# A change to a kernel

A Trainium2 kernel in raw Bass. Each change is traced through the code before it is run; then its result is given, and at the end why.

## The inputs

From the reference program:

~~~python
D_MODEL = 1024
BATCH = 1
SEQ = 128
DEPTH = 2
DEC_BATCH = 1
DEC_SEQ = 128
PAST_LEN = 128
GRID_W = 64
N_BRANCH = 4
BR_W = D_MODEL // N_BRANCH
MLA_HEADS = 4
MLA_NOPE = 64
MLA_ROPE = 32
MLA_QK = MLA_NOPE + MLA_ROPE
MLA_V = BR_W // MLA_HEADS
MLA_Q_LORA = 256
MLA_KV_LORA = 128
SC_W = BR_W
SC_K = 3
NA_HEADS = 4
NA_HD = BR_W // NA_HEADS
NA_W = NA_HEADS * NA_HD
NA_WIN_R = 8
NA_WIN_C = 16
CF_W = BR_W
CF_K = 31
D_FF = 3584
N_EXPERTS = 8
TOP_K = 2
D_FF_E = 3584
N_DENSE = (DEPTH + 1) // 2
N_MOE = DEPTH // 2
ROPE_THETA = 10000.0
EPS = 1e-6
Q_BLOCK = 128
DENSE_SWEEP_KEYS = 2048
_S1 = MLA_Q_LORA
_S2 = _S1 + MLA_KV_LORA + MLA_ROPE
_S3 = _S2 + 3 * SC_W
_S4 = _S3 + 3 * NA_W
_S5 = _S4 + 2 * CF_W
IN_COLS = _S5 + N_BRANCH * D_MODEL
IN_SPLITS = (_S1, _S2, _S3, _S4, _S5)
kernel_name = 'hybrid_diffusion_mla_natten_conv_step'
~~~

The reference program's inputs, by name, type and shape:

~~~text
x_prompt: float32 [1, 128, 1024]
x_sample: float32 [1, 128, 1024]
cache_mla_ckv: float32 [1, 2, 128, 128]
cache_mla_kpe: float32 [1, 2, 128, 32]
cache_na_k: float32 [1, 2, 128, 4, 64]
cache_na_v: float32 [1, 2, 128, 4, 64]
c: float32 [1, 1024]
c_ctx: float32 [1024]
w_ada: float32 [2, 1024, 6144]
b_ada: float32 [2, 6144]
g_norm1: float32 [2, 1024]
w_in: float32 [2, 1024, 6560]
g_qa: float32 [2, 256]
w_uq: float32 [2, 256, 384]
g_kva: float32 [2, 128]
w_ukv: float32 [2, 128, 512]
g_mla_q: float32 [2, 96]
g_mla_k: float32 [2, 96]
sc_w: float32 [2, 3, 256]
g_na_q: float32 [2, 64]
g_na_k: float32 [2, 64]
na_rpb: float32 [2, 4, 15, 31]
cf_w: float32 [2, 31, 256]
cf_b: float32 [2, 256]
cf_ln_g: float32 [2, 256]
cf_ln_b: float32 [2, 256]
w_br: float32 [2, 4, 256, 1024]
w_o: float32 [2, 1024, 1024]
g_norm2: float32 [2, 1024]
w_ff_gate: float32 [1, 1024, 3584]
w_ff_up: float32 [1, 1024, 3584]
w_ff_down: float32 [1, 3584, 1024]
w_router: float32 [1, 1024, 8]
w_e_gate: float32 [1, 8, 1024, 3584]
w_e_up: float32 [1, 8, 1024, 3584]
w_e_down: float32 [1, 8, 3584, 1024]
~~~

## The kernel

This version passes the check below. Parts that the changes do not touch are left out, as marked.

~~~python
import concourse.bass as bass
from concourse import mybir
from contextlib import ExitStack
F32 = mybir.dt.float32
F32R = mybir.dt.float32r
I32 = mybir.dt.int32
ALU = mybir.AluOpType
ACT = mybir.ActivationFunctionType
AX = mybir.AxisListType
P = 128
D = 1024
KT = D // P
TOK = 128
NT = 2 * TOK
DEPTH = 2
GRID_W = 64
# ... lines 17 to 22 left out
DFF = 3584
CHUNKS = DFF // 512
NEXP = 8
STRIP = 32
ITEM_STRIPS = (4, 2, 3, 3, 3, 2, 3, 2)
ITEM_RANK = (0, 7, 1, 2, 3, 6, 4, 5)
FIXED = NEXP - 1
# ... lines 30 to 32 left out
TURNED_STRIPS = 3
OVER = 512 // (STRIP * min(ITEM_STRIPS) + 1)
ITEMS = NEXP + OVER
VIRT = NEXP * (1 + LEVELS)
THREES = sum(1 for _n in ITEM_STRIPS[:FIXED] if _n == 3)
OTHERS = FIXED - THREES
# ... lines 39 to 45 left out
def strips_before(i):
    return strips_of(i - 1) if isinstance(i, int) else TURNED_STRIPS
# ... lines 48 to 61 left out
M_TOK, M_SC, M_CF, M_GATE, M_BR, M_O, M_HALVES = 0, 5, 8, 10, 26, 30, 34
def ffn_order():
    order = []
    for c in range(CHUNKS):
        order += [("gate", c), ("up", c)]
        if c:
            order.append(("down", c - 1))
    order.append(("down", CHUNKS - 1))
    return order
FFN = ffn_order()
# ... lines 72 to 88 stand in the diff
ADA_LEAD = (0, 2, 1, 3)
ADA_FIRST = len(ADA_LEAD)
ADA_MIX = {6: 4, 22: 5, 24: 6, 26: 7, 28: 8, 30: 9}
ADA_FF = {0: [(0, 10), (0, 11)]}
for _n, (_k, _c) in enumerate([("gate", 1), ("gate", 2), ("down", 0), ("gate", 3), ("down", 1), ("gate", 4),
                               ("down", 2), ("gate", 5), ("down", 3), ("gate", 6)]):
    ADA_FF[2 * FFN.index((_k, _c))] = [(1, _n)]
ADA_MIX1 = [(1, 10), (1, 11)]
ADA_BANK = (7, 4, 5, 6, 7, 7, 4, 7, 4, 7, 4, 5) \
    + tuple(1 if FFN[n // 2][0] == "gate" else 0 for n in sorted(ADA_FF)[1:]) + (4, 5)
# ... lines 99 to 108 left out
        for kind, i, n in MIXER:
# ... lines 110 to 124 left out
ADA_UNIT = []
MIX, FF = [[], []], []
for _s, (_kind, _l, _i, _n) in enumerate(SLOTS):
# ... lines 128 to 141 left out
def merged_at(h):
    first = 2 * (h - M_BR) - 2
# ... lines 144 to 147 left out
def build(nc, x_prompt, x_sample, cache_mla_ckv, cache_mla_kpe, cache_na_k, cache_na_v, c, c_ctx,
# ... lines 149 to 152 left out
    with ExitStack() as ctx:
# ... lines 154 to 158 left out
        big = sb("big", [P, 8192])
# ... lines 160 to 195 left out
        ps = ctx.enter_context(nc.psum_tensor("ps", [P, 8, 512], F32))
# ... lines 197 to 201 left out
        sq = big[:, 0:2048].rearrange("p (k t) -> p k t", k=KT)
        hF = big[:, 2048:4096].rearrange("p (k t) -> p k t", k=KT)
        xtok = big[:, 0:2048].rearrange("p (g d) -> p g d", g=2)
        rstd = big[:, 4096:4352]
        gates = big[:, :].rearrange("p (n j t) -> p n j t", n=4, j=8)
        bc = big[:, 6144:7168].rearrange("p (b t) -> p b t", b=4)
        cf = big[:, 7168:8192].rearrange("p (b t) -> p b t", b=4)
        ff_act = big[:, 0:1024].rearrange("p (b n) -> p b n", b=2)
# ... lines 210 to 217 stand in the diff
        sel = big[:, 3072:3328].rearrange("p (t s) -> p t s", t=2)
        selg = big[:, 3328:3584].rearrange("p (t s) -> p t s", t=2)
        selT = big[:, 3584:3840]
        arow = qk[:, 0:1024].rearrange("p (a n) -> p a n", a=2)
        mid_row = big[:, 2048:2560]
# ... lines 223 to 226 left out
        Pr = qk[:, 0:1536].rearrange("p (s h d) -> p s h d", s=3, h=HEADS)
        QTf = QT[:, :, :, :].rearrange("p g h t -> p (g h t)")
        KTf = KTt[:, :, :, :].rearrange("p s h t -> p (s h t)")
        qaT = QTf[:, 0:512].rearrange("p (a t) -> p a t", a=2)
# ... lines 231 to 236 stand in the diff
        kpc = small[:, 128:160]
        nakc = KV[:, 1, 0:256]
        navc = KV[:, 1, 256:512]
        ropet = big[:, 1024:1536].rearrange("p (a n) -> p a n", a=8)
        hank = KV[:, 2, :].rearrange("p (h k) -> p h k", h=HEADS)
        na_sq = big[:, 0:1024].rearrange("p (g d) -> p g d", g=2)
        ln_sq = QTf[:, 0:512]
        ln_sd = QTf[:, 512:768]
        wr = qk[:, 0:64].rearrange("p (k e) -> p k e", k=KT)
# ... lines 246 to 258 left out
        both = qk[:, 528:528 + 2 * VIRT].rearrange("p (t e) -> p t e", t=2)
# ... lines 260 to 262 left out
        before = big[:, 2048:2048 + 64 * LEVELS * LEVELS].rearrange("p (a e) -> p a e", a=8 * LEVELS)
        rconsts = qk[:, 1030:1030 + K_COLS - K_KEPT]
        ohk = qk[:, 1400:1400 + ITEMS * VIRT].rearrange("p (k e) -> p k e", k=ITEMS)
        wide = QTf[:, 0:2 * ITEMS * VIRT].rearrange("p (t k e) -> p t k e", t=2, k=ITEMS)
# ... lines 267 to 282 left out
        (stats_in, squared, qa_normed, na_ready, hank_in, bias_turned, bias_kept, latent_turned, latent_kept,
         qkv_done, qkv_kept, qk_ready, heads_turned, heads_kept, scores_done, max_done, exp_done,
         probs_turned, probs_kept, o_done, o_scaled, o_turned, o_hi, o_lo, b_ready, b_hi, b_lo, cf_used,
         conv_v, conv_ready, ln_sum, ln_sq_done, ln_sqsum, ln_ms, ln_sdone, ln_z, ln_th, ln_o, d_hi, d_lo,
         stored) = map(sem, (
             "stats_in squared qa_normed na_ready hank_in bias_turned bias_kept latent_turned latent_kept "
             "qkv_done qkv_kept qk_ready heads_turned heads_kept scores_done max_done exp_done "
# ... lines 290 to 300 stand in the diff
        def cols(w, l, a, n):
            return w[l, :, a:a + n].rearrange("(k p) n -> p k n", p=P)
        def slot_parts(kind, l, i):
            if kind == "ada":
                return (8, 512), cols(w_ada, l, 512 * i, 512)
            if kind == "tok":
                return (8, 416), cols(w_in, l, C_QA, 416)
            if kind == "na_qk":
                return (8, 512), cols(w_in, l, C_NA, 512)
            if kind == "na_v":
                return (8, 256), cols(w_in, l, C_NA + 512, 256)
            if kind == "sc":
                return (8, 256 if i else 512), cols(w_in, l, C_SC + 512 * i, 256 if i else 512)
            if kind == "cf":
                return (8, 512), cols(w_in, l, C_CF, 512)
# ... lines 316 to 326 left out
        def piece(H, c_):
# ... lines 328 to 330 left out
            width = {"tok": 416, "na_v": 256, "down": 1024}.get(kind, 256 if kind == "sc" and i else 512)
            depth = 4 if kind == "down" else 8
            whole = raw[:, s % RAW, 0:depth * width].rearrange("p (k n) -> p k n", k=depth)
            n = 2 * h + c_
            if kind == "down":
                k, w, part = 1, 1024, whole[:, n:n + 1, :]
            elif kind in ("tok", "na_qk"):
                k, w, part = 2, width, whole[:, 2 * n:2 * n + 2, :]
            else:
                k, w, part = 8, P, whole[:, :, P * n:P * n + P]
# ... lines 341 to 347 stand in the diff
        def ada_row(a):
            return mid_row if a == ADA_FIRST else arow[:, a % 2, :]
        def vector_bank(m):
            return (1, 2, 5, 6)[m]
# ... lines 352 to 355 left out
        def _(sp):
            sp.dma_start(consts[:, :], shape_consts[:, 0:K_KEPT]).then_inc(consts_in, 16)
            sp.dma_start(vrow[0:8, :], c_ctx.rearrange("(k p) -> k p", p=P)).then_inc(cond_in, 16)
            sp.dma_start(vrow[8:16, :], c[0].rearrange("(k p) -> k p", p=P)).then_inc(cond_in, 16)
            for s, (kind, l, i, n) in enumerate(SLOTS):
                (k, w), src = slot_parts(kind, l, i)
                if s >= RAW and SLOTS[s - RAW][0] == "ada":
                    sp.wait_ge(ada_used, ADA_SLOT.index(s - RAW) + 1)
                elif s >= RAW:
                    sp.wait_ge(lo_piece, 2 * (FIRST_HALF[s - RAW] + SLOTS[s - RAW][3]))
                dst = raw[:, s % RAW, 0:k * w].rearrange("p (k n) -> p k n", k=k)
                sp.dma_start(dst, src).then_inc(raw_landed[s % RAW], 16)
                if s == 0:
                    sp.dma_start(xtok[:, 0, :], x_prompt[0]).then_inc(x_in, 16)
# ... lines 370 to 383 stand in the diff
                        prior = LOADS * i + j - E_SLOTS
                        given_back(prior % LOADS, prior // LOADS)
                    elif j < RAW:
                        s = len(SLOTS) - RAW + j
                        sp.wait_ge(lo_piece, 2 * (FIRST_HALF[s] + SLOTS[s][3]))
                    elif j == RAW:
                        sp.wait_ge(piece_used, 2 * HALVES)
                    elif j == RAW + 4:
# ... lines 392 to 398 stand in the diff
            n_items = sp.value_load(itab[0:1, 0:1], min_val=NEXP, max_val=ITEMS)
            for i in range(1, FIXED):
                item_loads(sp.value_load(itab[0:1, i + 1:i + 2], min_val=0, max_val=NEXP - 1), i)
            with sp.Fori(FIXED, n_items) as i:
                e = sp.value_load(itab[0:1, bass.ds(i + 1, 1)], min_val=0, max_val=NEXP - 1)
                item_loads(e, i)
            for r in range(4):
                half = slice(512 * (r // 2), 512 * (r // 2) + 512)
                sp.wait_ge(out_ready, r + 1)
                sp.dma_start((y_prompt, y_sample)[r % 2][0, :, half], acc[:, r % 2, half]).then_inc(y_stored, 16)
            sp.wait_ge(y_stored, 64)
            sp.wait_ge(stored, 64 * DEPTH)
        @block.gpsimd
        def _(pool):
# ... lines 413 to 417 left out
            def load_vectors(l):
                for src, at, n in ((g_norm1[l], V_N1, 8), (g_norm2[l], V_N2, 8), (g_qa[l], V_QA, 2),
                                   (cf_b[l], V_CFB, 2), (cf_ln_g[l], V_LNG, 2), (cf_ln_b[l], V_LNB, 2)):
                    pool.dma_start(vrow[at:at + n, :], src.rearrange("(k p) -> k p", p=P)).then_inc(vrow_in, 16)
# ... lines 422 to 428 left out
            for l in range(DEPTH):
# ... lines 430 to 433 left out
                for dst, src in ((wuq[:, :, :], w_uq[l].rearrange("(k p) n -> p k n", p=P)),
# ... lines 435 to 440 left out
                    pool.dma_start(dst, src).then_inc(small_in, 16)
                pool.dma_start(ckc, cache_mla_ckv[0, l]).then_inc(cache_in, 16)
                pool.dma_start(kpc, cache_mla_kpe[0, l]).then_inc(cache_in, 16)
                for rq in range(2):
                    for rk in range(2):
                        src = bass.AP(na_rpb.tensor, l * 1860 + (rk - rq + 7) * 31 + 15 - (GRID_W - 1),
# ... lines 447 to 487 left out
        def _(act):
# ... lines 489 to 527 left out
            def squares(dst, src, kept):
                act.wait_ge(drained, kept)
                act.activation(dst, src, ACT.Square).then_inc(squared, 1)
            def keep_heads(u, d, first):
                act.wait_ge(heads_turned, 2 * u + (1 if first else 2))
# ... lines 533 to 539 left out
                else:
                    act.activation(KTf[0:d, 1024:1536], ps[0:d, 4, :], ACT.Copy).then_inc(heads_kept, 1)
            def exps(u, scale):
                act.wait_ge(max_done, u + 1)
                for s in range(3):
                    for h in range(HEADS):
                        b = HEADS * s + h
                        src = sbias[:, TOK * h:TOK * h + TOK] if u % 2 and s == 1 else \
# ... lines 548 to 642 left out
            def ff_task(hh):
                kind, ch = FFN[hh // 2]
                q = hh % 2
                if kind == "gate":
                    act.wait_ge(piece_used, 2 * (FF[hh] + 1))
                    if ch:
                        act.wait_ge(ff_hid_done, 2 * ch - 1 + q)
                    act.activation(ff_act[:, q, :], ps[:, q, :], ACT.Silu).then_inc(ff_act_done, 1)
                if kind == "up":
                    act.wait_ge(ff_hid_done, 2 * ch + q + 1)
                    if ch >= 2:
                        act.wait_ge(piece_used, ff_used("down", ch - 2))
                    a = 4 * (ch % 2) + 2 * q
                    act.activation(flat2(br_hi[:, a:a + 2, :]), ff_hid[:, q, :], ACT.Copy)\
                        .then_inc(ff_hi, 1)
                if hh == FFN_HALVES - 1:
                    for p in range(4):
                        act.wait_ge(ff_read, p + 1)
# ... lines 661 to 701 left out
            for n, b in enumerate(RES_BANKS):
                t, half = res_part(n)
                dst = gate2[t] if n >= 4 else acc[:, t, :]
                act.wait_ge(res_turned, n + 1)
                act.activation(dst[:, 512 * half:512 * half + 512], ps[:, b, :], ACT.Copy).then_inc(res_kept, 1)
            act.wait_ge(hF_done, 16)
            for n, b in enumerate((0, 2, 1, 3)):
                act.wait_ge(h2_turned, n + 1)
                half = slice(64 * (b % 2), 64 * (b % 2) + 64)
                act.activation(h2tok[:, b // 2, :].rearrange("t (k q) -> t q k", k=KT)[:, half, :],
                               ps[:, 4 + b, :].rearrange("t (q k) -> t q k", k=KT), ACT.Copy)\
                    .then_inc(h2_kept, 1)
            act.wait_ge(mask_done, 1)
            act.activation(tq[:, 4:6], tq[:, 4:6], ACT.Exp).then_inc(pair_exp, 1)
            def keep_gathered(n, S):
                act.wait_ge(xe_t, n)
                act.activation(xe[:, :, 0:STRIP * S].rearrange("p (b k) s -> p b k s", b=2),
                               ps[:, B_SIDE:B_SIDE + 2, 0:4 * STRIP * S].rearrange("p b (k s) -> p b k s", k=4),
                               ACT.Copy).then_inc(xe_kept, 1)
            def moved(dst, to, n, src):
                return act.activation(dst[to:to + n, :], src, ACT.Copy)
# ... lines 723 to 755 stand in the diff
                    act.activation(y_tok[0:rows, 512:1024], ps[0:rows, B_Y + 1, :], ACT.Copy).then_inc(y_kept, 1)
                else:
                    if S == 3:
                        for t in range(3):
                            ins = moved(y_part, STRIP * t, STRIP, ps[rows:P, Y_PARTS[t], :])
                        ins.then_inc(y_parted, 1)
                    else:
                        act.activation(y_tok[0:rows, 512:1024], ps[rows:P, B_Y + 1, :], ACT.Copy)\
                            .then_inc(y_kept, 1)
            keep_gathered(1, strips_of(0))
            for i in range(FIXED):
# ... lines 767 to 772 left out
        def _(dve):
# ... lines 774 to 900 left out
            def rope(l):
# ... lines 902 to 905 left out
                parts = []
# ... lines 907 to 936 left out
            def softmax_max(u, scale):
# ... lines 938 to 946 left out
                for s in range(3):
                    src = sbias if u % 2 and s == 1 else ps[:, 5 + s, :]
# ... lines 949 to 972 left out
            def tap(l, pad, taps, row, k, tile):
                src = pad[:, tile, :, k:k + TOK]
# ... lines 975 to 1099 left out
            def ff_task(hh):
                kind, ch = FFN[hh // 2]
                q = hh % 2
                if kind == "up":
                    n = 2 * ch + q + 1
                    dve.wait_ge(ff_act_done, n)
                    dve.wait_ge(piece_used, 2 * (FF[hh] + 1))
                    if ch:
                        dve.wait_ge(ff_hi, n - 2)
                    tt(ff_hid[:, q, :], ff_act[:, q, :], ps[:, 2 + q, :], ALU.mult).then_inc(ff_hid_done, 1)
                    dve.wait_ge(ff_hi, n)
                    a = 4 * (ch % 2) + 2 * q
                    tt(br_lo[:, a:a + 2, :].rearrange("p a b -> p (a b)"), ff_hid[:, q, :],
                       br_hi[:, a:a + 2, :].bitcast(F32).rearrange("p a b -> p (a b)"), ALU.subtract)\
                        .then_inc(ff_lo, 1)
                if hh == FFN_HALVES - 1:
                    for j in range(KT):
                        if j == KT - 2:
                            dve.wait_ge(piece_used, ff_used("down", CHUNKS - 1))
                        elif j % 2 == 0:
                            dve.wait_ge(ff_sum, j // 2 + 1)
# ... lines 1121 to 1125 left out
                        if j % 2:
                            ins.then_inc(ff_read, 1)
# ... lines 1128 to 1156 left out
            dve.wait_ge(lg_done, 1)
# ... lines 1158 to 1173 left out
            def slots_of(dst, src, q, S, done):
                rows = STRIP * S
# ... lines 1176 to 1178 left out
                ins.then_inc(done, 1)
# ... lines 1180 to 1191 left out
            dve.wait_ge(counted, 1)
            link(dve.tensor_copy(counts, ps[:, 3, 16:24]))
            def staged_select(n, src, S):
                dve.tensor_copy(stage, src).then_inc(staged, 1)
# ... lines 1196 to 1238 left out
            for q in range(3):
# ... lines 1240 to 1247 left out
                    for m in range(1, LEVELS):
                        link(ts(both[:, :, NEXP * (m + 1):NEXP * (m + 2)], both[:, :, NEXP * m:NEXP * (m + 1)],
                                -float(OVER_CAP), None, ALU.add))
                for t in range(2):
                    ins = tt(wide[:, t, :, :], ohk, both[:, t, :].unsqueeze(1).to_broadcast([P, ITEMS, VIRT]),
# ... lines 1253 to 1263 stand in the diff
                    tt(part, gated, part, ALU.add).then_inc(done, 1)
            def four(a):
                return a.rearrange("r (q k) -> r q k", k=4)
# ... lines 1267 to 1286 stand in the diff
                        select(i + 1, more)
                if S == 3:
                    dve.wait_ge(y_parted, u + 1)
                    tt(y_tok[0:rows, 512:1024], ps[0:rows, B_Y + 1, :], y_part[0:rows, :], ALU.add)\
                        .then_inc(y_kept, 1)
            dve.wait_ge(res_kept, 8)
            for i in range(FIXED):
                experts(i, threes_before(i), strips_of(i + 1))
            n_items = dve.value_load(itab[0:1, 0:1], min_val=NEXP, max_val=ITEMS)
# ... lines 1296 to 1302 stand in the diff
            def mm3(out, a_hi, a_lo, b_hi, b_lo, start, stop, shared=False):
                mm(out, a_hi, b_hi, start=start, stop=False, skip_group_check=shared)
                mm(out, a_hi, b_lo, start=False, stop=False, skip_group_check=shared)
                return mm(out, a_lo, b_hi, start=False, stop=stop, skip_group_check=shared)
            def turn(out, x):
                return pe.transpose(out, x, ident[0:x.shape[0], 0:x.shape[0]])
            def tok(g):
                return slice(TOK * g, TOK * g + TOK)
            pe.wait_ge(consts_in, 16)
            pe.wait_ge(cond_in, 32)
            turn(ps[:, 7, 0:16], vrow[0:16, :]).then_inc(cond_turned, 1)
# ... lines 1314 to 1321 left out
            def turn_vectors(m):
# ... lines 1323 to 1327 left out
                turn(ps[:, vector_bank(m), 0:n], brow if m == 1 else vrow[0:n, :]).then_inc(v_turned, 1)
# ... lines 1329 to 1333 left out
            def ada(a):
                s = ADA_SLOT[a]
                bank = ada_bank(a)
# ... lines 1337 to 1347 left out
                elif a >= 22:
                    pe.wait_ge(ff_read, 4)
                elif a >= 12:
                    kind, ch = FFN[sorted(ADA_FF)[a - 11] // 2]
                    pe.wait_ge(ff_act_done, 2 * ch if kind == "gate" else 2 * ch + 4)
# ... lines 1353 to 1425 left out
            def attention_step(l, h):
# ... lines 1427 to 1453 left out
                if h == 5:
                    pe.wait_ge(qkv_kept, 5 * l + 4)
                    mm(ps[:, 4, :], ckvT[:, 256:384], wukv[:, :], start=True, stop=True).then_inc(qkv_done, 1)
# ... lines 1457 to 1499 left out
            def mixer_half(l, h):
# ... lines 1501 to 1513 left out
                for c_ in range(2):
                    pe.wait_ge(lo_piece, 2 * H + c_ + 1)
                    _, wh, wl = piece(H, c_)
                    if kind in ("tok", "na_qk"):
                        for g in range(2):
                            bank, n = (2 + g, 512) if kind == "na_qk" else (g, 416)
# ... lines 1520 to 1540 left out
                    else:
                        bank = h - M_O if kind == "out" else h % 4
# ... lines 1543 to 1551 left out
            def ff(hh):
                kind, ch = FFN[hh // 2]
                q = hh % 2
                if kind == "down":
                    pe.wait_ge(ff_lo, 2 * ch + q + 1)
                    pe.wait_ge(mod_kept, 12)
                elif ch:
                    pe.wait_ge(ff_hid_done if kind == "up" else ff_act_done, 2 * ch - 1 + q)
                if kind == "gate":
                    done = [ADA_UNIT.index(u) for n in ADA_FF if 0 < n < hh for u in ADA_FF[n]]
                    if done:
                        pe.wait_ge(mod_kept, max(done) + 1)
                for c_ in range(2):
                    pe.wait_ge(lo_piece, 2 * FF[hh] + c_ + 1)
                    _, wh, wl = piece(FF[hh], c_)
                    if kind == "down":
                        x = 4 * (ch % 2) + 2 * q + c_
                        first, last = (ch, q, c_) == (0, 0, 0), (ch, q, c_) == (CHUNKS - 1, 1, 1)
                        for j in range(KT):
# ... lines 1571 to 1573 left out
                            if last and j in (1, 3, 5):
                                ins.then_inc(ff_sum, 1)
                    else:
                        bank = 2 * (kind == "up") + q
# ... lines 1578 to 1616 left out
            for n, b in enumerate(RES_BANKS):
                t, half = res_part(n)
# ... lines 1619 to 1628 left out
            for p in range(4):
# ... lines 1630 to 1634 left out
                if p == 3:
                    ins.then_inc(lg_done, 1)
                if p % 2 == 0:
                    pe.wait_ge(res_kept, 4 if p == 0 else 8)
                for g in range(2):
                    for k in (2 * p, 2 * p + 1):
                        ins = turn(ps[:, 4 + 2 * g + k // 4, P * (k % 4):P * (k % 4) + P], hF[:, k, tok(g)])
                    if p % 2:
                        ins.then_inc(h2_turned, 1)
# ... lines 1644 to 1646 left out
            mm(ps[:, 1, 8:16], ones[:, :], mask[:, 0, :], start=False, stop=True).then_inc(pos_done, 1)
            mm(ps[:, 3, 16:24], ones[:, :], mask[:, 0, :], start=True, stop=False)
            mm(ps[:, 3, 16:24], ones[:, :], mask[:, 1, :], start=False, stop=True).then_inc(counted, 1)
            pe.wait_ge(h2_kept, 4)
            def gather(n, S, turned):
                rows = STRIP * S
                pe.wait_ge(sel_done, n)
                for k in range(KT):
                    for t in range(2):
                        ins = mm(ps[:, B_SIDE + k // 4, rows * (k % 4):rows * (k % 4) + rows],
                                 h2tok[:, t, P * k:P * k + P], sel[:, t, 0:rows], start=(t == 0), stop=(t == 1))
                ins.then_inc(xe_t, 1)
                pe.wait_ge(selg_done, n)
                for t in range(2):
                    ins = turn(ps[0:STRIP * turned, B_LAST, TOK * t:TOK * t + TOK], selg[:, t, 0:STRIP * turned])
                ins.then_inc(selT_t, 1)
            def strip(bank, t):
                return ps[STRIP * t:STRIP * t + STRIP, bank, :]
            def landed(kind, ch, i, u):
                j, w = e_load(kind, ch, i)
                place = e_place(j, i)
                if isinstance(i, int):
                    pe.wait_ge(e_landed[place], 16 * ((LOADS * i + j) // E_SLOTS + 1))
                else:
                    fixed = len(range(place, LOADS * FIXED, E_SLOTS))
# ... lines 1672 to 1716 stand in the diff
                wd = landed("down", ch, i, u)
                first, last = ch == 0, ch == CHUNKS - 1
                def hidden(k, t):
                    return hidT[:, ch % 2, k, STRIP * t:STRIP * t + STRIP]
                def half(k, n):
                    return wd[:, k, 512 * n:512 * n + 512]
                if first and (not isinstance(i, int) or i):
                    pe.wait_ge(item_added, i * 4)
                rounds = 2 * S
                for r in range(rounds):
                    if r == rounds - (1 if S == 2 else 2) and not last:
                        turn_hidden(S, ch + 1, i)
                    if S == 2:
                        for t in range(4):
                            ins = mm(strip(B_Y + t // 2, t), hidden(r, t % 2), half(r, t // 2), start=first and r == 0,
                                     stop=last and r == 3)
                        continue
                    n, k = divmod(r, 4)
                    for t in range(S):
                        ins = mm(strip(B_Y + n, t), hidden(k, t), half(k, n), start=first and k == 0,
                                 stop=last and k == (1 if n and S == 3 else 3))
                    if S == 3:
                        t, k = divmod(r, 2)
# ... lines 1740 to 1768 stand in the diff
                experts(i, threes_before(i), strips_of(i + 1))
            n_items = pe.value_load(itab[0:1, 0:1], min_val=NEXP, max_val=ITEMS)
            with pe.Fori(THREES, n_items - OTHERS) as u:
                experts(u + OTHERS, u, OVER_STRIPS)
            last = pe.value_load(itab[0:1, 1 + ITEMS:2 + ITEMS], min_val=NEXP - 1, max_val=ITEMS - 1)
            scatter(last, TURNED_STRIPS)
_INS = ['x_prompt', 'x_sample', 'cache_mla_ckv', 'cache_mla_kpe', 'cache_na_k', 'cache_na_v', 'c', 'c_ctx',
        'w_ada', 'b_ada', 'g_norm1', 'w_in', 'g_qa', 'w_uq', 'g_kva', 'w_ukv', 'g_mla_q', 'g_mla_k', 'sc_w',
        'g_na_q', 'g_na_k', 'na_rpb', 'cf_w', 'cf_b', 'cf_ln_g', 'cf_ln_b', 'w_br', 'w_o', 'g_norm2',
        'w_ff_gate', 'w_ff_up', 'w_ff_down', 'w_router', 'w_e_gate', 'w_e_up', 'w_e_down']
# ... lines 1779 to 1804 left out
def kernel(**inputs):
# ... lines 1806 to 1811 left out
    for name in _INS + ["shape_consts"]:
        a = shape_constants() if name == "shape_consts" else _np.ascontiguousarray(inputs[name])
        arrays[f"in_{name}_dram"] = a
        args.append(nc.dram_tensor(f"in_{name}_dram", a.shape, _mybir.dt.from_np(a.dtype), kind="ExternalInput").ap())
    for i, shape in enumerate(_OUTS):
        dt = _mybir.dt.from_np(_np.dtype("float32"))
        args.append(nc.dram_tensor(f"out_{i}_dram", shape, dt, kind="ExternalOutput").ap())
# ... lines 1819 to 1821 left out
~~~

## The check

Each version is built for the chip and then run in the instruction-level simulator with its race detector on. The run must end, and the outputs must be finite and agree with the reference within bounds. A version can fail by a data race, a semaphore race, a deadlock, NaN or inf, wrong values, a read of memory that it has not written, or a refusal by the build. The simulator fills memory that was never written with NaN and refuses most reads of bytes that still belong to an earlier tile.

## Change 1, to the kernel above

~~~diff
--- before.py
+++ after.py
@@ -72,17 +72,23 @@
 FFN_HALVES = 2 * len(FFN)
 E_SLOTS = 9
 LOOP_SLOTS = 7
-E_LOADS = [("up", 0), ("gate", 0)]
-for _c in range(1, CHUNKS):
-    E_LOADS += [("up", _c), ("gate", _c), ("down", _c - 1)]
-E_LOADS.append(("down", CHUNKS - 1))
+PAIRS = CHUNKS // 2
+STEPS = 2 * PAIRS + 1
+E_LOADS = [(_kind, _q) for _q in range(2) for _kind in ("up", "gate")]
+for _q in range(2, STEPS):
+    E_LOADS += [("up", _q), ("gate", _q), ("down", _q - 2)]
+E_LOADS += [("down", STEPS - 2), ("down", STEPS - 1)]
 LOADS = len(E_LOADS)
+def short_bank(ch):
+    return (B_GATE, B_UP, B_LATE, B_LATE_UP)[ch % 4] if ch < CHUNKS - 1 else B_LATE
 def e_place(j, i):
     return (LOADS * i + j if isinstance(i, int) else LOADS * FIXED + j % LOOP_SLOTS) % E_SLOTS
 B_GATE, B_UP, B_TURN, B_Y, B_SIDE, B_LAST = 0, 1, 2, 3, 5, 7
-UP_PARTS = (B_GATE, B_UP, B_TURN)
+B_LATE, B_LATE_UP = B_SIDE, B_SIDE + 1
+UP_PARTS = (B_GATE, B_UP, B_LATE)
 Y_PARTS = (B_Y, B_Y + 1, B_LAST)
-SCATTER_BANKS = (B_SIDE, B_SIDE + 1, B_Y, B_Y + 1)
+SCATTER_BANKS = (B_TURN, B_Y, B_Y + 1, B_Y)
+SCATTER_LAST = (B_TURN, B_Y, B_Y + 1, B_GATE)
 E_SELECT = 2
 MIXER = [("tok", 0, 2), ("na_qk", 0, 2), ("na_v", 0, 1), ("sc", 0, 2), ("sc", 1, 1), ("cf", 0, 2)] \
     + [("gates", c, 2) for c in range(8)] + [("branch", c, 2) for c in range(2)] + [("out", c, 2) for c in range(2)]
@@ -210,8 +216,7 @@
         ff_hid = big[:, 1024:2048].rearrange("p (b n) -> p b n", b=2)
         h2tok = big[:, 4096:6144].rearrange("p (g d) -> p g d", g=2)
         acc = big[:, 6144:8192].rearrange("p (g d) -> p g d", g=2)
-        e_gate = big[:, 0:512]
-        e_hidden = big[:, 512:1024]
+        e_gates = (big[:, 0:512], big[:, 1536:2048])
         up_part = big[:, 1024:1536]
         y_part = big[:, 1536:2048]
         y_tok = big[:, 2048:3072]
@@ -231,6 +236,7 @@
         ckvT = KTf[:, 0:384]
         sbias = KV[:, 0, :]
         xe = KTf[:, 0:KT * P].rearrange("p (k s) -> p k s", k=KT)
+        e_hiddens = (big[:, 512:1024], KTf[:, 1024:1536])
         hidT = QTf[:, 0:8 * P].rearrange("p (b k s) -> p b k s", b=2, k=4)
         O = tokA[:, :, 0:256]
         ckc = qk[:, 1536:1664]
@@ -290,11 +296,11 @@
              "probs_turned probs_kept o_done o_scaled o_turned o_hi o_lo b_ready b_hi b_lo cf_used "
              "conv_v conv_ready ln_sum ln_sq_done ln_sqsum ln_ms ln_sdone ln_z ln_th ln_o d_hi d_lo "
              "stored").split())
-        (ff_sum, selg_done, counted, ff_act_done, ff_hid_done, ff_hi, ff_lo, ff_read, lg_done, h2_turned, h2_kept,
+        (ff_sum, selg_done, counted, step_done, ff_act_done, ff_hid_done, ff_hi, ff_lo, ff_read, lg_done, h2_turned, h2_kept,
          mask_done, pos_done, tab_done, staged, sel_done, selT_t, selT_kept, xe_t, xe_kept,
          gate_done, up_done, part_done, up_parted, up_sum, e_hid, e_turn, e_kept, down_done, y_parted, y_first, y_kept, sc_fill,
          res_turned, res_kept, sc_gated, pair_exp, item_added, out_ready, y_stored) = map(sem, (
-             "ff_sum selg_done counted ff_act_done ff_hid_done ff_hi ff_lo ff_read lg_done h2_turned h2_kept "
+             "ff_sum selg_done counted step_done ff_act_done ff_hid_done ff_hi ff_lo ff_read lg_done h2_turned h2_kept "
              "mask_done pos_done tab_done staged sel_done selT_t selT_kept xe_t xe_kept "
              "gate_done up_done part_done up_parted up_sum e_hid e_turn e_kept down_done y_parted y_first y_kept sc_fill "
              "res_turned res_kept sc_gated pair_exp item_added out_ready y_stored").split())
@@ -341,7 +347,7 @@
             return (part,) + tuple(x[:, buf, 0:k * w].rearrange("p (k n) -> p k n", k=k) for x in (whi, wlo))
         def e_load(kind, ch, i):
             j = E_LOADS.index((kind, ch))
-            k = 4 if kind == "down" else 8
+            k = 8 if kind != "down" and ch == STEPS - 1 else 4
             return j, e_slot[e_place(j, i)].rearrange("p (k n) -> p k n", k=k)
         def filled(l, f):
             return 2 * (MIX[l][1 if f < 2 else 3 if f < 4 else f] + 1)
@@ -370,14 +376,25 @@
                     sp.dma_start(xtok[:, 1, :], x_sample[0]).then_inc(x_in, 16)
             def given_back(j, i):
                 kind, ch = E_LOADS[j]
-                sp.wait_ge({"gate": gate_done, "up": up_done, "down": down_done}[kind], i * CHUNKS + (ch + 1))
+                if kind == "down":
+                    sp.wait_ge(down_done, i * CHUNKS + (ch + 1))
+                elif ch % 2 == 0 and ch < STEPS - 1:
+                    sp.wait_ge(step_done, i * PAIRS + (ch // 2 + 1))
+                else:
+                    sp.wait_ge(gate_done, i * CHUNKS + (ch + 1))
+                    sp.wait_ge(up_done, i * CHUNKS + (ch + 1))
             def item_loads(e, i):
                 for j, (kind, ch) in enumerate(E_LOADS):
                     if kind == "down":
-                        src = w_e_down[0, bass.ds(e, 1), 512 * ch:512 * ch + 512, :]
+                        src = w_e_down[0, bass.ds(e, 1), 512 * ch:512 * ch + 512, :]\
+                            .rearrange("a (p k) n -> p (a k) n", p=P)
                     else:
                         w = w_e_gate if kind == "gate" else w_e_up
-                        src = w[0, bass.ds(e, 1), :, 512 * ch:512 * ch + 512]
+                        src = w[0, bass.ds(e, 1), :, 512 * ch:512 * ch + 512] if ch == STEPS - 1 else \
+                            w[0, bass.ds(e, 1), :, 1024 * (ch // 2):1024 * (ch // 2) + 1024]
+                        src = src.rearrange("a (p k) n -> p (a k) n", p=P)
+                        if ch < STEPS - 1:
+                            src = src[:, 4 * (ch % 2):4 * (ch % 2) + 4, :]
                     if not isinstance(i, int):
                         given_back((j - LOOP_SLOTS) % LOADS, i if j >= LOOP_SLOTS else i - 1)
                     elif LOADS * i + j >= E_SLOTS:
@@ -392,7 +409,7 @@
                         sp.wait_ge(stored, 64 * DEPTH)
                         sp.wait_ge(res_turned, 4)
                         sp.wait_ge(hF_done, 16)
-                    sp.dma_start(e_load(kind, ch, i)[1], src.rearrange("a (p k) n -> p (a k) n", p=P))\
+                    sp.dma_start(e_load(kind, ch, i)[1], src)\
                         .then_inc(e_landed[e_place(j, i)], 16)
             item_loads(0, 0)
             sp.wait_ge(tab_done, 1)
@@ -723,33 +740,61 @@
             def experts(i, u, more):
                 S = strips_of(i)
                 rows = STRIP * S
-                for ch in range(CHUNKS):
-                    if S == 3:
-                        for t in range(3):
-                            if t == 1:
-                                act.wait_ge(gate_done, i * CHUNKS + (ch + 1))
-                                act.activation(e_gate[0:rows, :], ps[0:rows, B_GATE, :], ACT.Silu)
-                            act.wait_ge(part_done, u * (3 * CHUNKS) + (3 * ch + t + 1))
-                            ins = moved(up_part, STRIP * t, STRIP, ps[rows:P, UP_PARTS[t], :])
-                    else:
-                        act.wait_ge(gate_done, i * CHUNKS + (ch + 1))
-                        ins = act.activation(e_gate[0:rows, :], ps[0:rows, B_GATE, :], ACT.Silu)
-                        if S == 2:
-                            act.wait_ge(up_done, i * CHUNKS + (ch + 1))
-                            ins = moved(up_part, 0, rows, ps[rows:P, B_UP, :])
-                    ins.then_inc(up_parted, 1)
-                    if ch == CHUNKS - 1 and more is not None:
-                        keep_gathered(i + 2, more)
+                def silu(ch, bank):
+                    act.wait_ge(gate_done, i * CHUNKS + (ch + 1))
+                    return act.activation(e_gates[ch % 2][0:rows, :], ps[0:rows, bank, :], ACT.Silu)
+                def up_moved(n, t):
+                    act.wait_ge(part_done, u * (3 * PAIRS + 3) + (3 * n + t + 1))
+                    return moved(up_part, STRIP * t, STRIP, ps[rows:P, UP_PARTS[t], :])
+                def short_ready(ch):
+                    silu(ch, short_bank(ch))
+                    act.wait_ge(up_done, i * CHUNKS + (ch + 1))
+                    if ch:
+                        act.wait_ge(e_hid, i * CHUNKS + ch)
+                    moved(up_part, 0, rows, ps[rows:P, short_bank(ch), :]).then_inc(up_parted, 1)
+                def keep_hidden(ch):
+                    turned = rows if isinstance(i, int) else STRIP * TURNED_STRIPS
                     act.wait_ge(e_turn, i * CHUNKS + (ch + 1))
-                    turned = rows if isinstance(i, int) else STRIP * TURNED_STRIPS
                     act.activation(hidT[:, ch % 2, :, 0:turned],
                                    ps[:, B_TURN, 0:4 * turned].rearrange("p (k s) -> p k s", k=4),
                                    ACT.Copy).then_inc(e_kept, 1)
-                    if ch == 0:
+                for p in range(PAIRS):
+                    if S == 2:
+                        short_ready(2 * p)
+                        short_ready(2 * p + 1)
+                    else:
+                        silu(2 * p, B_GATE).then_inc(up_parted, 1)
+                        if S == 3:
+                            up_moved(p, 0)
+                            up_moved(p, 1)
+                            silu(2 * p + 1, B_LATE)
+                            up_moved(p, 2).then_inc(up_parted, 1)
+                        else:
+                            silu(2 * p + 1, B_LATE).then_inc(up_parted, 1)
+                    keep_hidden(2 * p)
+                    if p == 0:
+                        turned = rows if isinstance(i, int) else STRIP * TURNED_STRIPS
                         act.wait_ge(selT_t, i + 1)
                         if not isinstance(i, int) or i:
                             act.wait_ge(sc_fill, i * 4)
                         act.activation(selT[0:turned, :], ps[0:turned, B_LAST, 0:NT], ACT.Copy).then_inc(selT_kept, 1)
+                    if p < PAIRS - 1:
+                        keep_hidden(2 * p + 1)
+                final = CHUNKS - 1
+                if S == 2:
+                    short_ready(final)
+                else:
+                    if S == 3:
+                        up_moved(PAIRS, 0)
+                        up_moved(PAIRS, 1)
+                        silu(final, B_GATE)
+                        up_moved(PAIRS, 2).then_inc(up_parted, 1)
+                    else:
+                        silu(final, B_GATE).then_inc(up_parted, 1)
+                keep_hidden(final - 1)
+                keep_hidden(final)
+                if more is not None:
+                    keep_gathered(i + 2, more)
                 act.wait_ge(down_done, i * CHUNKS + CHUNKS)
                 act.activation(y_tok[0:rows, 0:512], ps[0:rows, B_Y, :], ACT.Copy).then_inc(y_first, 1)
                 if S == 4:
@@ -1253,11 +1298,11 @@
                              ALU.mult)
                 link(ins)
                 link(dve.tensor_reduce(tab[:, q, :, 0:ITEMS], wide, AX.X, ALU.add))
-            def add_scattered(i, done):
-                for r in range(4):
+            def add_scattered(i, done, parts=range(4), banks=SCATTER_BANKS):
+                for r in parts:
                     half = slice(512 * (r // 2), 512 * (r // 2) + 512)
                     part = acc[:, r % 2, half]
-                    gated = ps[:, SCATTER_BANKS[r], :]
+                    gated = ps[:, banks[r], :]
                     dve.wait_ge(sc_fill, i * 4 + (r + 1))
                     tt(gated, gated, gate2[r % 2][:, half], ALU.mult).then_inc(sc_gated, 1)
                     dve.wait_ge(sc_gated, i * 4 + (r + 1))
@@ -1267,20 +1312,26 @@
             def experts(i, u, more):
                 S = strips_of(i)
                 rows = STRIP * S
+                prior = None if isinstance(i, int) and i == 0 else i - 1 if isinstance(i, int) else u + (OTHERS - 1)
+                if prior is not None:
+                    add_scattered(prior, item_added, range(3))
                 for ch in range(CHUNKS):
                     dve.wait_ge(up_parted, i * CHUNKS + (ch + 1))
-                    up = up_part[0:rows, :] if S == 2 else ps[0:rows, B_UP, :]
-                    if S != 2:
+                    final = ch == CHUNKS - 1
+                    if S == 2 or S == 3 and (ch % 2 or final):
+                        up = up_part[0:rows, :]
+                    else:
                         dve.wait_ge(up_done, i * CHUNKS + (ch + 1))
-                    if S == 3:
-                        tt(up_part[0:rows, :], up, up_part[0:rows, :], ALU.add).then_inc(up_sum, 1)
-                        dve.wait_ge(up_sum, u * CHUNKS + (ch + 1))
-                        up = up_part[0:rows, :]
-                    tt(e_hidden[0:rows, :].rearrange("r (k q) -> r q k", k=4), four(up), four(e_gate[0:rows, :]),
-                       ALU.mult).then_inc(e_hid, 1)
-                    if ch == 0 and (not isinstance(i, int) or i):
-                        add_scattered(i - 1 if isinstance(i, int) else u + (OTHERS - 1), item_added)
-                    if ch == E_SELECT and more is not None:
+                        up = ps[0:rows, B_LATE_UP if ch % 2 else B_UP, :]
+                    if S == 3 and final:
+                        dve.wait_ge(up_done, i * CHUNKS + (ch + 1))
+                        tt(up, ps[0:rows, B_UP, :], up, ALU.add).then_inc(up_sum, 1)
+                        dve.wait_ge(up_sum, u + 1)
+                    tt(e_hiddens[ch % 2][0:rows, :].rearrange("r (k q) -> r q k", k=4), four(up),
+                       four(e_gates[ch % 2][0:rows, :]), ALU.mult).then_inc(e_hid, 1)
+                    if ch == 1 and prior is not None:
+                        add_scattered(prior, item_added, range(3, 4))
+                    if ch == E_SELECT + 1 and more is not None:
                         dve.wait_ge(selT_t, i + 1)
                         if isinstance(i, int) and i == FIXED - 1:
                             dve.memset(selg[:, :, OVER_CAP:STRIP * TURNED_STRIPS], 0.0)
@@ -1296,7 +1347,7 @@
             with dve.Fori(THREES, n_items - OTHERS) as u:
                 experts(u + OTHERS, u, OVER_STRIPS)
             last = dve.value_load(itab[0:1, 1 + ITEMS:2 + ITEMS], min_val=NEXP - 1, max_val=ITEMS - 1)
-            add_scattered(last, out_ready)
+            add_scattered(last, out_ready, range(4), SCATTER_LAST)
         @block.tensor
         def _(pe):
             mm = pe.matmul
@@ -1672,45 +1723,78 @@
                     laps = LOADS // LOOP_SLOTS
                     pe.wait_ge(e_landed[place], u * (16 * laps) + 16 * (fixed - laps * THREES + j // LOOP_SLOTS + 1))
                 return w
-            def gate_up(S, ch, i, u):
+            def gate_up(S, q, i, u):
                 def tokens(k, t):
                     return xe[:, k, STRIP * t:STRIP * t + STRIP]
-                wu = landed("up", ch, i, u)
-                wg = landed("gate", ch, i, u)
+                single = q == STEPS - 1
+                first, last = q % 2 == 0, q % 2 == 1 or single
+                k0, depth = (0, KT) if single else (4 * (q % 2), 4)
+                ch = q // 2 * 2
+                wide = 1 if single else 2
+                wu = landed("up", q, i, u)
+                wg = landed("gate", q, i, u)
+                if S != 2 and q and first:
+                    pe.wait_ge(e_hid, i * CHUNKS + ch)
+                def cols(w, k, n):
+                    return w[:, k, 512 * n:512 * n + 512]
                 if S == 4:
-                    for w, bank, done in ((wg, B_GATE, gate_done), (wu, B_UP, up_done)):
-                        for k in range(KT):
-                            for t in range(4):
-                                ins = mm(strip(bank, t), tokens(k, t), w[:, k, :], start=(k == 0), stop=(k == KT - 1))
-                        ins.then_inc(done, 1)
-                if S == 3:
+                    for n in range(wide):
+                        for w, bank, done in ((wg, (B_GATE, B_LATE)[n], gate_done), (wu, (B_UP, B_LATE_UP)[n], up_done)):
+                            for k in range(depth):
+                                for t in range(4):
+                                    ins = mm(strip(bank, t), tokens(k0 + k, t), cols(w, k, n), start=first and k == 0,
+                                             stop=last and k == depth - 1)
+                            if last:
+                                ins.then_inc(done, 1)
+                if S == 3 and single:
                     for r in range(12):
-                        if r == 8 and ch:
-                            pe.wait_ge(e_kept, i * CHUNKS + ch)
                         t, k = divmod(r, 4)
                         ins = mm(strip(UP_PARTS[t], 3), tokens(4 + k, t), wu[:, 4 + k, :], start=(k == 0),
                                  stop=(k == 3))
                         if k == 3:
                             ins.then_inc(part_done, 1)
-                        w, bank, k, last = (wg, B_GATE, r, 7) if r < 8 else (wu, B_UP, r - 8, 3)
+                        w, bank, k, end = (wg, B_GATE, r, 7) if r < 8 else (wu, B_UP, r - 8, 3)
                         for t in range(3):
-                            ins = mm(strip(bank, t), tokens(k, t), w[:, k, :], start=(k == 0), stop=(k == last))
-                        if k == last and r >= 7:
+                            ins = mm(strip(bank, t), tokens(k, t), w[:, k, :], start=(k == 0), stop=(k == end))
+                        if k == end and r >= 7:
                             ins.then_inc(gate_done if r == 7 else up_done, 1)
+                if S == 3 and not single:
+                    for r in range(12):
+                        n, k = divmod(r, 4)
+                        w, half, bank, done = ((wg, 0, B_GATE, gate_done), (wu, 0, B_UP, up_done),
+                                               (wg, 1, B_LATE, gate_done))[n]
+                        ins = mm(strip(UP_PARTS[n], 3), tokens(k0 + k, n), cols(wu, k, 1), start=first and k == 0,
+                                 stop=last and k == 3)
+                        if last and k == 3:
+                            ins.then_inc(part_done, 1)
+                        for t in range(3):
+                            ins = mm(strip(bank, t), tokens(k0 + k, t), cols(w, k, half), start=first and k == 0,
+                                     stop=last and k == 3)
+                            if last and r == 11 and t == 0:
+                                ins.then_inc(up_done, 1)
+                        if last and k == 3:
+                            ins.then_inc(done, 1)
                 if S == 2:
-                    for k in range(KT):
-                        for t in range(2):
-                            ins = mm(strip(B_GATE, t), tokens(k, t), wg[:, k, :], start=(k == 0), stop=(k == KT - 1))
-                        if k == KT - 1:
-                            ins.then_inc(gate_done, 1)
-                        for t in range(2):
-                            ins = mm(strip(B_UP, 2 + t), tokens(k, t), wu[:, k, :], start=(k == 0), stop=(k == KT - 1))
-                    ins.then_inc(up_done, 1)
+                    for n in range(wide):
+                        bank = short_bank(ch + n)
+                        for k in range(depth):
+                            for t in range(2):
+                                ins = mm(strip(bank, t), tokens(k0 + k, t), cols(wg, k, n), start=first and k == 0,
+                                         stop=last and k == depth - 1)
+                            if last and k == depth - 1:
+                                ins.then_inc(gate_done, 1)
+                            for t in range(2):
+                                ins = mm(strip(bank, 2 + t), tokens(k0 + k, t), cols(wu, k, n), start=first and k == 0,
+                                         stop=last and k == depth - 1)
+                        if last:
+                            ins.then_inc(up_done, 1)
+                if not last:
+                    ins.then_inc(step_done, 1)
             def turn_hidden(S, ch, i):
                 rows = STRIP * (S if isinstance(i, int) else TURNED_STRIPS)
                 pe.wait_ge(e_hid, i * CHUNKS + (ch + 1))
                 for k in range(4):
-                    ins = turn(ps[:, B_TURN, rows * k:rows * k + rows], e_hidden[0:rows, P * k:P * k + P])
+                    ins = turn(ps[:, B_TURN, rows * k:rows * k + rows], e_hiddens[ch % 2][0:rows, P * k:P * k + P])
                 ins.then_inc(e_turn, 1)
             def down(S, ch, i, u):
                 pe.wait_ge(e_kept, i * CHUNKS + (ch + 1))
@@ -1740,29 +1824,34 @@
                         ins = mm(strip(Y_PARTS[t], 3), hidden(2 + k, t), half(2 + k, 1), start=first and k == 0,
                                  stop=last and k == 1)
                 ins.then_inc(down_done, 1)
-            def scatter(i, S):
+            def scatter(i, S, parts=range(4), banks=SCATTER_LAST):
                 rows = STRIP * S
-                pe.wait_ge(y_first, i + 1)
-                pe.wait_ge(selT_kept, i + 1)
-                for r in range(4):
+                if 0 in parts:
+                    pe.wait_ge(y_first, i + 1)
+                    pe.wait_ge(selT_kept, i + 1)
+                for r in parts:
                     if r == 2:
                         pe.wait_ge(y_kept, i + 1)
-                    mm(ps[:, SCATTER_BANKS[r], :], selT[0:rows, TOK * (r % 2):TOK * (r % 2) + TOK],
+                    mm(ps[:, banks[r], :], selT[0:rows, TOK * (r % 2):TOK * (r % 2) + TOK],
                        y_tok[0:rows, 512 * (r // 2):512 * (r // 2) + 512], start=True, stop=True).then_inc(sc_fill, 1)
             def experts(i, u, more):
                 S = strips_of(i)
+                prior = None if isinstance(i, int) and i == 0 else i - 1 if isinstance(i, int) else u + (OTHERS - 1)
                 pe.wait_ge(xe_kept, i + 1)
-                for ch in range(CHUNKS):
-                    gate_up(S, ch, i, u)
-                    if ch == 0:
-                        if not isinstance(i, int) or i:
-                            scatter(i - 1 if isinstance(i, int) else u + (OTHERS - 1), strips_before(i))
+                for q in range(STEPS):
+                    gate_up(S, q, i, u)
+                    if q == 0 and prior is not None:
+                        scatter(prior, strips_before(i), range(3), SCATTER_BANKS)
+                    if q == 1:
+                        if prior is not None:
+                            pe.wait_ge(item_added, i * 4 - 2)
+                            scatter(prior, strips_before(i), range(3, 4), SCATTER_BANKS)
                         turn_hidden(S, 0, i)
-                    else:
-                        if ch == CHUNKS - 1:
-                            pe.wait_ge(selT_kept, i + 1)
-                            gather(i + 2, more, more if isinstance(i, int) and i < FIXED - 1 else TURNED_STRIPS)
-                        down(S, ch - 1, i, u)
+                    if q > 1:
+                        down(S, q - 2, i, u)
+                down(S, CHUNKS - 2, i, u)
+                pe.wait_ge(selT_kept, i + 1)
+                gather(i + 2, more, more if isinstance(i, int) and i < FIXED - 1 else TURNED_STRIPS)
                 down(S, CHUNKS - 1, i, u)
             gather(1, strips_of(0), strips_of(0))
             for i in range(FIXED):
~~~

### Trace

**1. The diff, hunk by hunk.**
- Constants: PAIRS=3 and STEPS=7. `E_LOADS` is reordered. B_LATE=5 and B_LATE_UP=6. `UP_PARTS` is (0,1,5). `SCATTER_BANKS` goes from (5,6,3,4) to (2,3,4,3). `SCATTER_LAST` is (2,3,4,0).
- Views: `e_gates` takes big 0:512 and 1536:2048, the second sharing bytes with `y_part`. `e_hiddens` takes big 512:1024 and KTf 1024:1536.
- New semaphore `step_done`.
- `e_load`, `given_back`, `item_loads`: weight loads become K-halves of 1024 columns.
- ACT `experts`: pairs of chunks, `up_moved`, `short_ready`; `keep_gathered` moves to after the last `keep_hidden`.
- DVE: `add_scattered` takes parts and banks, split 0..2 and 3.
- PE: `gate_up` by step, `turn_hidden` with two buffers, `scatter` split, `gather` after `down(CHUNKS - 2)`.

**2. Load counts.** LOADS = 4 + 5*3 + 2 = 21, a multiple of LOOP_SLOTS 7. Slot tiles are 4x1024 or 8x512, both 4096 columns. j=0..6 are up0, gate0, up1, gate1, up2, gate2, down0, and in the dynamic loop j=7 (up3) needs up0 back, which step q=0 gives. PE consumes in nearly that order, so no cycle appears here.

**3. Returning slots.** `step_done` rises on `if not last`, at q=0,2,4, which is three per item, matching `i * PAIRS + (ch // 2 + 1)`. For odd q, `gate_done` and `up_done` each reach ch+1: q=1 gives 2, q=3 gives 4, q=5 gives 6, and q=6 gives 7. With S=3, q=1, r=11, the last read of `wu` is the strip-3 matmul. `up_done` sits on the next matmul, and the Trainium skill's TensorE page says matmuls complete in program order. The slots come back safely.

**4. Gate and up banks.** Can q=2 overwrite banks 0, 1, 5 or 6 too early? For S of 3 or 4, `pe.wait_ge(e_hid, i * CHUNKS + ch)` with ch=2 requires chunks 0 and 1 multiplied. The ACT reads precede that through `up_parted`. For q=4 and q=6 the wait is 4 and 6. With S=2 the banks run 0,1,5,6,0,1,5. Chunk 4 begins after `down(1)`, which turned chunk 2 (e_hid 3), so chunks 0 and 1 are gone. Chunk 6 in bank 5 follows `down(3)`, past chunk 2.

**5. Gather banks.** `gather` writes banks 5 and 6 after `down(5)`, which contains `turn_hidden(S, 6, i)` waiting on e_hid 7i+7. All reads of banks 5 and 6 are finished by then.

**6. SBUF reuse.**
- `e_gates[1]` shares bytes with `y_part`. The next item's `silu(1)` waits for `gate_done` from q=1, which PE issues after scatter part 2 and its `pe.wait_ge(y_kept, i + 1)`. DVE's `y_part` read is therefore over.
- `e_hiddens[1]` lies past `xe` (KTf 0:1024). Chunk 3 rewrites it after q=3, and `turn_hidden` of chunk 1 ran in `down(0)` at q=2.
- `up_part` for the final S=3 chunk is written after `part_done` of q=6, behind the PE wait for e_hid 6.

**7. Hang?** Item i, S=3: DVE first waits sc_fill 4(i-1)+1..+3, and PE fills those after q=0. PE then waits `item_added` >= 4i-2, meaning parts 0 and 1 are added, and DVE gives that without needing q=1. ACT's selT copy waits sc_fill 4i after e_turn 7i+1; PE fills part 3 before that turn. At the end, `keep_hidden(5)` needs the turn in `down(4)` at q=6, and `keep_hidden(6)` the one in `down(5)`. Both come without needing ACT's later work.

**8. Scatter part 0, bank 2.** The previous item's last hidden tile was copied out before e_kept 7, which `down(6)` awaited. The new `turn_hidden(0)` follows item_added >= 4i-2, so DVE has finished bank 2.

**9. Scatter part 1, bank 3.** Part 1 used to write bank 6; now it writes bank 3, which is B_Y. Its waits are `pe.wait_ge(y_first, i + 1)` and `pe.wait_ge(selT_kept, i + 1)`; `y_kept` is awaited only at `if r == 2`. Who still reads bank 3 after `y_first`? ACT increments `y_first` on the copy of `ps[0:rows, B_Y, :]`. Then for S=3 it runs `moved(y_part, STRIP * t, STRIP, ps[rows:P, Y_PARTS[t], :])`. At t=0, `Y_PARTS[0]` is B_Y, so it reads partitions 96:128 of bank 3. That read is announced only through `y_parted`, DVE, then `y_kept`.

**10. Does another wait cover it?** Take item 3, with prior item 2 (S=3).
- `xe_kept` 4 comes from `keep_gathered`, which ACT now runs before its `down_done` wait, hence before the moved read.
- `gate_up` at q=0 has only `landed` waits, because its `e_hid` wait needs `q and first`. The loads behind `landed` are gated by PE's own counters.
- `selT_kept` 3 was raised early in item 2.
- `item_added` is awaited only at q=1 and in `down(0)`, after parts 0..2.

Nothing links the t=0 move to the part 1 matmul, whose output `ps[:, 3, :]` covers all 128 partitions, including 96:128. Engine queues are independent, so q=0's duration is no ordering. This is a write after read with no edge, on the same bank and quadrant, the pairing that the Trainium skill's PSUM page describes as a collision between two engines.

**11. Which items, and the rest.** Item 0 (S=4) reads only rows of bank 3 under `y_first` and bank 4 under `y_kept`. Item 1 (S=2) has bank 3 in strips 0 and 1 only, and its other copy reads bank 4. The exposed priors are items 2, 3, 4 and 6. Part 2 (bank 4) waits `y_kept`. Part 3 (bank 3) waits for part 1's add, and `down(0)` waits `item_added` 4i before reusing banks 3 and 4.

**12. Weighing.** Load order, slot returns, gate and up banks and the waits all close. The one open place is scatter part 1 into bank 3 against ACT's strip-3 copy, first met going from item 2 to item 3. The missing order holds on every schedule, although q=0's matmuls may separate the accesses in time. The expected result is a data race report.

Verdict before the run: it fails with a data race (chance of passing: 10 in 100).

### Result

The version failed with a data race.

~~~text
PsumBankConflict: PSUM bank conflict (core 0): PE WRITE(ps) and the earlier Activation READ(ps) both use PSUM bank 3, partitions 96-127, and nothing orders them: the earlier instruction is Activation instruction #583 and engine PE is only synchronized with Activation instructions through #582.
Prior Instruction I-2619 : ACT Activation out=[dt.float32@big_set+1536:[[8192, 32], [1, 512]]] in=[dt.float32@ps_set+394752:[[4096, 32], [1, 512]], 0, 1, 0] func=ActivationFunctionType.Copy 
Current Instruction I-13269 :  PE Matmult out=[dt.float32@ps_set+1536:[[4096, 128], [1, 512]]] in=[dt.float32@big_set+2048:[[8192, 96], [1, 512]], dt.float32@big_set+3712:[[8192, 96], [1, 128]]] start_tensor_calc=True stop_tensor_calc=True tile_size=(128, 128) tile_position=(0, 0)  update:S[sc_fill]++1
~~~

## Trying a fix

Steps 9 to 11 found this fault. The write, with `selT` at 3712 and `y_tok` at 2048, is scatter part 1; I-2619, ACT #583, is the `t=0` move from bank 3, partitions 96-127. Part 1 needs the `y_kept` wait, which also covers `SCATTER_LAST`, also bank 3.

~~~diff
--- before.py
+++ after.py
@@ -1831,5 +1831,5 @@
                     pe.wait_ge(selT_kept, i + 1)
                 for r in parts:
-                    if r == 2:
+                    if r == 1:
                         pe.wait_ge(y_kept, i + 1)
                     mm(ps[:, banks[r], :], selT[0:rows, TOK * (r % 2):TOK * (r % 2) + TOK],
~~~

For three strips, `y_kept` follows DVE's wait on `y_parted`, which the last of ACT's three moves raises, so part 1 then comes after the bank 3 read. Part 2 stays covered, since it follows part 1 on PE. The earlier wait closes no cycle: ACT and DVE finish the prior item after `down_done` without needing part 1. The remaining risk is a second fault in the dynamic items or the last scatter, which the stopped run may not have reached. Chance of passing: 88 in 100.

The patched version passed the check.

With part 1 waiting for `y_kept`, the check reports no unordered access to bank 3 and no deadlock; the patched version was not run on a chip. It cures the fault, giving up part 1's overlap with the `y_kept` work, which two- and four-strip items did not need to lose. The last scatter always serves an item of the dynamic loop, because `last` is at least `NEXP - 1`, which equals `FIXED`. Whether it had the fault at all turns on `OVER_STRIPS`, which is set in lines left out. If it did, part 1 in `SCATTER_LAST` could instead take `B_GATE` and part 3 `B_Y`, with the wait left at `r == 2` there (not run).

## Why change 1 failed

The deciding rule is order by bank and quadrant: a semaphore raised before another engine's last read of a bank, in a quadrant that a write touches, does not by itself order that write after the read. It comes from the message and the Trainium skill's PSUM page. In the passing kernel part 1 wrote bank 6, and banks 3 and 4 came after `y_kept`. That page reports a colliding TensorE write and ScalarE read as an error with wrong data, so a chip is exposed; q=0's matmuls may hide it in time (not run).

The trace in hindsight. Steps 9 and 10 decided it, and both hold. The patched version's pass leaves no checker complaint about the load order, slot returns, gate banks and shared SBUF bytes closed in steps 2 to 8. That items 2 and 3 met the check first rests on the code's order; the message does not name them.

To carry over. When a PSUM output moves to another bank, list every access by another engine to that bank on the partition quadrants the output covers, and check that the waits before the write order it after all of them rather than only after the first copy.
